# Start-up order of the latent projection: split first activation load, two token tiles interleaved chunk by chunk, and earlier turns of tiles 2 and 3

A Trainium2 kernel in raw Bass, reviewed for correctness before it was run.

## The reference

~~~python
import jax, jax.numpy as jnp
from jax import lax
import numpy as np
D_MODEL = 1024
BATCH = 1
SEQ = 1024
DEPTH = 1
DEC_BATCH = 8
DEC_SEQ = 8
PAST_LEN = 4096
PAGE_SIZE = 128
MLA_HEADS = 8
NOPE_DIM = 64
ROPE_DIM = 32
V_DIM = 64
Q_LORA = 384
KV_LORA = 256
MLA_WIDTH = MLA_HEADS * V_DIM
MLA_SCALE = (NOPE_DIM + ROPE_DIM) ** -0.5
ROPE_THETA = 10000.0
Q_BLOCK = 128
CONV_DIM = D_MODEL // 2
CONV_WIDTH = 3
MEM_LEN = 256
X_HEADS = 4
X_HEAD_DIM = 128
X_WIDTH = X_HEADS * X_HEAD_DIM
X_SCALE = X_HEAD_DIM ** -0.5
N_BRANCH = 3
NORM_EPS = 1e-6
DEEPNORM_ALPHA = (2 * DEPTH) ** 0.25
DEEPNORM_BETA = (8 * DEPTH) ** -0.25
NEG_INF = -1e30
SPLIT_SIZES = (Q_LORA, KV_LORA, ROPE_DIM, MLA_WIDTH,
               CONV_DIM, CONV_DIM, CONV_DIM, CONV_DIM,
               X_WIDTH, X_WIDTH, N_BRANCH * D_MODEL)
IN_COLS = int(sum(SPLIT_SIZES))
SPLIT_POINTS = tuple(int(v) for v in np.cumsum(SPLIT_SIZES)[:-1])
kernel_name = "hybrid_mla_shortconv_memxattn_step"
def _rms_norm(x, g):
    xf = x.astype(jnp.float32)
    y = xf * lax.rsqrt(jnp.mean(xf * xf, axis=-1, keepdims=True) + NORM_EPS)
    return (y * g.astype(jnp.float32)).astype(x.dtype)
def _layer_norm(x, g, b):
    xf = x.astype(jnp.float32)
    mu = jnp.mean(xf, axis=-1, keepdims=True)
    var = jnp.mean(jnp.square(xf - mu), axis=-1, keepdims=True)
    y = (xf - mu) * lax.rsqrt(var + NORM_EPS)
    return (y * g.astype(jnp.float32) + b.astype(jnp.float32)).astype(x.dtype)
def _rope(x, pos):
    half = ROPE_DIM // 2
    inv_freq = ROPE_THETA ** (-jnp.arange(half, dtype=jnp.float32) * (2.0 / ROPE_DIM))
    ang = pos.astype(jnp.float32)[:, None] * inv_freq[None, :]
    shape = (ang.shape[0],) + (1,) * (x.ndim - 3) + (half,)
    cos = jnp.cos(ang).reshape(shape)
    sin = jnp.sin(ang).reshape(shape)
    xf = x.astype(jnp.float32)
    x1, x2 = xf[..., :half], xf[..., half:]
    return jnp.concatenate([x1 * cos - x2 * sin, x1 * sin + x2 * cos], axis=-1).astype(x.dtype)
def _project(h, pos, w_in, q_norm_g, kv_norm_g, w_uq, w_uk):
    b, s, _ = h.shape
    (c_q, c_kv, k_r, z_mla, conv_b, conv_c, conv_h, z_conv,
     q_x, z_x, gates) = jnp.split(h @ w_in, SPLIT_POINTS, axis=-1)
    q = (_rms_norm(c_q, q_norm_g) @ w_uq).reshape(b, s, MLA_HEADS, NOPE_DIM + ROPE_DIM)
    q_lat = jnp.einsum("bshn,chn->bshc", q[..., :NOPE_DIM], w_uk)
    q_rope = _rope(q[..., NOPE_DIM:], pos)
    c_kv = _rms_norm(c_kv, kv_norm_g)
    k_r = _rope(k_r, pos)
    pre = conv_c * conv_h
    q_x = q_x.reshape(b, s, X_HEADS, X_HEAD_DIM)
    return q_lat, q_rope, c_kv, k_r, z_mla, conv_b, pre, z_conv, q_x, z_x, gates
def _latent_attention(q_lat, q_rope, ckv, kr, q_pos, k_pos):
    scores = (jnp.einsum("bqhc,btc->bhqt", q_lat, ckv)
              + jnp.einsum("bqhr,btr->bhqt", q_rope, kr)).astype(jnp.float32) * MLA_SCALE
    mask = k_pos[None, :] <= q_pos[:, None]
    scores = jnp.where(mask, scores, NEG_INF)
    p = jax.nn.softmax(scores, axis=-1).astype(ckv.dtype)
    return jnp.einsum("bhqt,btc->bqhc", p, ckv)
def _mla_prompt(q_lat, q_rope, c_kv, k_r, w_uv):
    b, s = q_lat.shape[:2]
    nb = s // Q_BLOCK
    pos = jnp.arange(s, dtype=jnp.int32)
    def to_blocks(t):
        return jnp.moveaxis(t.reshape((b, nb, Q_BLOCK) + t.shape[2:]), 1, 0)
    def one_block(args):
        ql, qr, qp = args
        return _latent_attention(ql, qr, c_kv, k_r, qp, pos)
    o = lax.map(one_block, (to_blocks(q_lat), to_blocks(q_rope), pos.reshape(nb, Q_BLOCK)))
    o = jnp.moveaxis(o, 0, 1).reshape(b, s, MLA_HEADS, KV_LORA)
    return jnp.einsum("bshc,chv->bshv", o, w_uv).reshape(b, s, MLA_WIDTH)
def _mla_sample(q_lat, q_rope, c_kv_new, k_r_new, cache_ckv, cache_kr, layer, page_table, w_uv):
    b, s = q_lat.shape[:2]
    past = page_table.shape[1] * PAGE_SIZE
    k_pos = jnp.arange(past + s, dtype=jnp.int32)
    q_pos = past + jnp.arange(s, dtype=jnp.int32)
    def one_seq(args):
        pt, ql, qr, cn, kn = args
        ckv = jnp.concatenate([cache_ckv[layer, pt].reshape(past, KV_LORA), cn], axis=0)
        kr = jnp.concatenate([cache_kr[layer, pt].reshape(past, ROPE_DIM), kn], axis=0)
        return _latent_attention(ql[None], qr[None], ckv[None], kr[None], q_pos, k_pos)[0]
    o = lax.map(one_seq, (page_table, q_lat, q_rope, c_kv_new, k_r_new))
    return jnp.einsum("bshc,chv->bshv", o, w_uv).reshape(b, s, MLA_WIDTH)
def _short_conv(pre, prev, conv_w):
    s = pre.shape[1]
    full = jnp.concatenate([prev, pre], axis=1)
    out = sum(conv_w[k] * full[:, k:k + s] for k in range(CONV_WIDTH))
    return out, full[:, -(CONV_WIDTH - 1):]
def _mem_kv(mem, w_mk, w_mv):
    b, m, _ = mem.shape
    return ((mem @ w_mk).reshape(b, m, X_HEADS, X_HEAD_DIM),
            (mem @ w_mv).reshape(b, m, X_HEADS, X_HEAD_DIM))
def _cross_attention(q_x, mem_k, mem_v):
    b, s = q_x.shape[:2]
    scores = jnp.einsum("bshd,bmhd->bhsm", q_x, mem_k).astype(jnp.float32) * X_SCALE
    p = jax.nn.softmax(scores, axis=-1).astype(mem_v.dtype)
    return jnp.einsum("bhsm,bmhd->bshd", p, mem_v).reshape(b, s, X_WIDTH)
def _merge(h, y_mla, z_mla, y_conv, z_conv, y_x, z_x, gates,
           w_p_mla, w_p_conv, w_p_x, w_o, ln_g, ln_b):
    b, s, d = h.shape
    g = jax.nn.sigmoid(gates.astype(jnp.float32)).astype(h.dtype).reshape(b, s, N_BRANCH, d)
    m = (g[:, :, 0] * ((y_mla * jax.nn.silu(z_mla)) @ w_p_mla)
         + g[:, :, 1] * ((y_conv * jax.nn.silu(z_conv)) @ w_p_conv)
         + g[:, :, 2] * ((y_x * jax.nn.silu(z_x)) @ w_p_x))
    return _layer_norm(DEEPNORM_ALPHA * h + m @ w_o, ln_g, ln_b)
def setup_inputs(seed: int = 0) -> dict:
    key = jax.random.key(seed)
    ks = iter(jax.random.split(key, 32))
    def nrm(shape, scale=1.0):
        return jax.random.normal(next(ks), shape, jnp.float32) * scale
    n_pages = PAST_LEN // PAGE_SIZE
    n_used = DEC_BATCH * n_pages
    n_pool = n_used + n_used // 4
    page_table = jax.random.permutation(next(ks), n_pool)[:n_used].reshape(DEC_BATCH, n_pages).astype(jnp.int32)
    L = DEPTH
    return {
        "x_prompt": nrm((BATCH, SEQ, D_MODEL)),
        "x_sample": nrm((DEC_BATCH, DEC_SEQ, D_MODEL)),
        "mem_prompt": nrm((BATCH, MEM_LEN, D_MODEL)),
        "cache_ckv": nrm((L, n_pool, PAGE_SIZE, KV_LORA)),
        "cache_kr": nrm((L, n_pool, PAGE_SIZE, ROPE_DIM)),
        "cache_conv": nrm((L, DEC_BATCH, CONV_WIDTH - 1, CONV_DIM)),
        "cache_mem_k": nrm((L, DEC_BATCH, MEM_LEN, X_HEADS, X_HEAD_DIM)),
        "cache_mem_v": nrm((L, DEC_BATCH, MEM_LEN, X_HEADS, X_HEAD_DIM)),
        "page_table": page_table,
        "w_in": nrm((L, D_MODEL, IN_COLS), D_MODEL ** -0.5),
        "q_norm_g": 1.0 + nrm((L, Q_LORA), 0.01),
        "kv_norm_g": 1.0 + nrm((L, KV_LORA), 0.01),
        "w_uq": nrm((L, Q_LORA, MLA_HEADS * (NOPE_DIM + ROPE_DIM)), Q_LORA ** -0.5),
        "w_uk": nrm((L, KV_LORA, MLA_HEADS, NOPE_DIM), KV_LORA ** -0.5),
        "w_uv": nrm((L, KV_LORA, MLA_HEADS, V_DIM), KV_LORA ** -0.5),
        "conv_w": nrm((L, CONV_WIDTH, CONV_DIM), CONV_WIDTH ** -0.5),
        "w_mk": nrm((L, D_MODEL, X_WIDTH), D_MODEL ** -0.5),
        "w_mv": nrm((L, D_MODEL, X_WIDTH), D_MODEL ** -0.5),
        "w_p_mla": nrm((L, MLA_WIDTH, D_MODEL), MLA_WIDTH ** -0.5),
        "w_p_conv": nrm((L, CONV_DIM, D_MODEL), CONV_DIM ** -0.5),
        "w_p_x": nrm((L, X_WIDTH, D_MODEL), X_WIDTH ** -0.5),
        "w_o": nrm((L, D_MODEL, D_MODEL), DEEPNORM_BETA * D_MODEL ** -0.5),
        "ln_g": 1.0 + nrm((L, D_MODEL), 0.01),
        "ln_b": nrm((L, D_MODEL), 0.01),
    }
def reference(x_prompt, x_sample, mem_prompt, cache_ckv, cache_kr, cache_conv, cache_mem_k,
              cache_mem_v, page_table, w_in, q_norm_g, kv_norm_g, w_uq, w_uk, w_uv, conv_w,
              w_mk, w_mv, w_p_mla, w_p_conv, w_p_x, w_o, ln_g, ln_b):
    pos_p = jnp.arange(x_prompt.shape[1], dtype=jnp.float32)
    pos_s = PAST_LEN + jnp.arange(x_sample.shape[1], dtype=jnp.float32)
    hp, hs = x_prompt, x_sample
    ckv_p, kr_p, conv_p, memk_p, memv_p, ckv_s, kr_s, conv_s = [], [], [], [], [], [], [], []
    for l in range(DEPTH):
        (q_lat, q_rope, c_kv, k_r, z_mla, conv_b, pre, z_conv,
         q_x, z_x, gates) = _project(hp, pos_p, w_in[l], q_norm_g[l], kv_norm_g[l], w_uq[l], w_uk[l])
        y_mla = _mla_prompt(q_lat, q_rope, c_kv, k_r, w_uv[l])
        zero_prev = jnp.zeros((hp.shape[0], CONV_WIDTH - 1, CONV_DIM), pre.dtype)
        conv_out, conv_state = _short_conv(pre, zero_prev, conv_w[l])
        mem_k, mem_v = _mem_kv(mem_prompt, w_mk[l], w_mv[l])
        y_x = _cross_attention(q_x, mem_k, mem_v)
        hp = _merge(hp, y_mla, z_mla, conv_b * conv_out, z_conv, y_x, z_x, gates,
                    w_p_mla[l], w_p_conv[l], w_p_x[l], w_o[l], ln_g[l], ln_b[l])
        ckv_p.append(c_kv); kr_p.append(k_r); conv_p.append(conv_state)
        memk_p.append(mem_k); memv_p.append(mem_v)
        (q_lat, q_rope, c_kv, k_r, z_mla, conv_b, pre, z_conv,
         q_x, z_x, gates) = _project(hs, pos_s, w_in[l], q_norm_g[l], kv_norm_g[l], w_uq[l], w_uk[l])
        y_mla = _mla_sample(q_lat, q_rope, c_kv, k_r, cache_ckv, cache_kr, l, page_table, w_uv[l])
        conv_out, conv_state = _short_conv(pre, cache_conv[l], conv_w[l])
        y_x = _cross_attention(q_x, cache_mem_k[l], cache_mem_v[l])
        hs = _merge(hs, y_mla, z_mla, conv_b * conv_out, z_conv, y_x, z_x, gates,
                    w_p_mla[l], w_p_conv[l], w_p_x[l], w_o[l], ln_g[l], ln_b[l])
        ckv_s.append(c_kv); kr_s.append(k_r); conv_s.append(conv_state)
    return (hp, hs,
            jnp.stack(ckv_p), jnp.stack(kr_p), jnp.stack(conv_p),
            jnp.stack(memk_p), jnp.stack(memv_p),
            jnp.stack(ckv_s), jnp.stack(kr_s), jnp.stack(conv_s))
_drawn_inputs = setup_inputs
def setup_inputs(seed=0):
    import zlib
    import numpy as np
    out = dict(_drawn_inputs(seed))
    spreads = {}
    factors = {'cache_ckv': 8.0,
     'cache_kr': 8.0,
     'cache_mem_k': 4.407,
     'cache_mem_v': 3.513,
     'q_norm_g': 8.0,
     'kv_norm_g': 5.642,
     'w_uq': 3.374,
     'w_uk': 3.754,
     'w_p_x': 3.294,
     'ln_g': 5.643,
     'ln_b': 5.817}
    for name, (base, spread) in spreads.items():
        noise = np.random.default_rng([zlib.crc32(name.encode()), seed]).standard_normal(out[name].shape)
        drawn = base * np.exp(spread * noise) if base else spread * noise
        out[name] = __import__('jax').numpy.asarray(drawn.astype(out[name].dtype))
    for name, factor in factors.items():
        out[name] = (out[name] * factor).astype(out[name].dtype)
    return out
~~~

## The kernel before

This version passed the check below.

Parts that the change does not touch are left out, as marked.

~~~python
from contextlib import ExitStack
import numpy as np
import concourse.bass as bass
from concourse import mybir
F32 = mybir.dt.float32
F32R = mybir.dt.float32r
I32 = mybir.dt.int32
ALU = mybir.AluOpType
ACT = mybir.ActivationFunctionType
AX = mybir.AxisListType.X
P = 128
BANK = 512
TOP = 229344
D = 1024
KT = D // P
SEQ, DECB, DECS, MEM = 1024, 8, 8, 256
CONV_W = 3
NS = DECB * DECS
T = SEQ + NS
NPT = SEQ // P
NT = NPT + 1
PAST, PAGE = 4096, 128
NPAGES = PAST // PAGE
H, NOPE, ROPE, VD = 8, 64, 32, 64
QK = NOPE + ROPE
HALF = ROPE // 2
QL, KVL = 384, 256
QT, CT = QL // P, KVL // P
MLAW, CONVD, XH, XD = H * VD, D // 2, 4, 128
XW = XH * XD
LAT = QL + KVL + ROPE
MLA_SCALE = float(QK) ** -0.5
X_SCALE = float(XD) ** -0.5
EPS = 1e-6
ALPHA = 2.0 ** 0.25
NEG = -1e30
C_ZM = LAT
C_B = C_ZM + MLAW
C_C = C_B + CONVD
C_H = C_C + CONVD
C_ZC = C_H + CONVD
C_QX = C_ZC + CONVD
C_ZX = C_QX + XW
C_G = C_ZX + XW
KV_EARLY, KV_MID, DEC_SPACE = 2, 3, 61088
PIECES = [(0, 384), (384, 352), (736, 352)]
NP = len(PIECES)
PW = T // 4
KH = KT // 2
B11, T1, T3, T4, T2, B21, B22 = range(7)
GW = PW // 2
def rows(i):
    return P if i < NPT else NS
def f32(ap):
# ... lines 55 to 65 left out
def project_latents(nc, ps, a, k, at):
    m = Map(nc, k["low"])
    xs, junk = m("p1_xs", [P, 2, D]), m("p1_junk", [P, QL])
    W = LAT + XW
    m = Map(nc, k["high"])
    RAW, CUT = 7, 256
    wr = m("p1_wr", [P, RAW, LAT])
    NW = 2 * KT
# ... lines 74 to 100 left out
    SETS = 8
    size = 4 * 4 * GW
    places = [at - (4 - z) * size for z in range(4)] + [k["qkv_at"] + z * size for z in range(3)] + [k["w_end"]]
    t_raw = [Map(nc, where)(f"p1_t_raw{z}", [P, 4, GW]) for z, where in enumerate(places)]
    assert k["qkv_at"] + 3 * size <= w_at + 8 * KT * LAT and k["w_end"] + size <= k["top"] - 4 * 3 * P
    NGR = 4 * KH
    def t_set(n):
        return (n % 4, n // 4) if n < NGR // 2 else (4 + n % 4, (n - NGR // 2) // 4)
    def t_place(n):
        return (n % (NGR // 2)) // 2, n // (NGR // 2), slice(n % 2 * GW, (n % 2 + 1) * GW)
    w_in = a["w_in"][0]
    with ExitStack() as c:
        sem = lambda n: k["sem"]("p1_" + n)
        x_stored = sem("x_stored")
        got, mean, root, rs, normed = sem("got"), sem("mean"), sem("root"), sem("rs"), sem("normed")
        kr_step, uq_step, w_split, kv_split, kv_low = (sem("kr_step"), sem("uq_step"), sem("w_split"), sem("kv_split"),
                                                       sem("kv_low"))
        consts = sem("consts")
        x_in = [sem("x_in0"), sem("x_in1")]
        w_got = [sem(f"w_in{j}") for j in range(RAW)]
        wl2_done = sem("wl2_done")
        turned, xh_done, xl_done = sem("turned"), sem("xh_done"), sem("xl_done")
        wh_done, wl_done = sem("wh_done"), sem("wl_done")
        lat_done, squared, kept = sem("lat_done"), sem("squared"), sem("kept")
        qx_done, qx_kept, zeroed = sem("qx_done"), sem("qx_kept"), sem("zeroed")
        t_step = sem("t_step")
        t_out = [sem(f"t_out{z}") for z in range(SETS)]
        block = c.enter_context(nc.Block())
        @block.sync
        def _(sp):
            sp.dma_start(k["ident"][:, :], a["ident"]).then_inc(consts, 16)
            def w_dma(u):
                if u >= RAW:
                    sp.wait_ge(wl_done, u - RAW + 1)
                    if u - RAW < KT:
                        sp.wait_ge(wl2_done, u - RAW + 1)
                src = w_in[u % KT * P:(u % KT + 1) * P]
# ... lines 138 to 140 left out
                z, _ = t_set(n)
                kt, pp, cols = t_place(n)
                cols = slice(pp * PW + cols.start, pp * PW + cols.stop)
                sp.wait_ge(t_step, 4 * (n + 1))
                sp.dma_start(k["t_kept"][:, :, kt, cols].rearrange("b p w -> p b w"), t_raw[z][:, :, :]
                             ).then_inc(t_out[z], 16)
            def b_store(n):
                blk, part, pp = n // 4, n // 2 % 2, n % 2
                kh, th = ((0, 0), (1, 0), (1, 1))[blk]
                tiles = -((2 * pp + th + 1) * -PW // P)
                sp.wait_ge((xh_done, xl_done)[part], tiles)
                src = (xh, xl)[part][:, kh * KH:(kh + 1) * KH, (2 * pp + th) * PW:(2 * pp + th + 1) * PW]
                sp.dma_start(k["x_kept"][(B11, B21, B22)[blk]][part][:, :, pp * PW:(pp + 1) * PW], f32(src)
                             ).then_inc(x_stored, 16)
            def x_dma(i):
                if i >= 2:
                    sp.wait_ge(turned, i - 1)
                src = a["x_prompt"][0, i * P:(i + 1) * P] if i < NPT else a["x_sample"].rearrange("b s d -> (b s) d")
                sp.dma_start(xs[0:rows(i), i % 2, :], src).then_inc(x_in[i % 2], 16)
            x_dma(0)
            for u in range(4):
                w_dma(u)
            x_dma(1)
            for u in range(4, KT):
                w_dma(u)
            for i in range(2, NT):
                x_dma(i)
                if i < 6:
                    w_dma(KT + 2 * i - 4)
                    w_dma(KT + 2 * i - 3)
                if 5 <= i < 8:
                    b_store(4 * (i - 5))
                    b_store(4 * (i - 5) + 2)
            sp.dma_start(k["uq"][:, :, :], a["w_uq"][0].rearrange("(t p) n -> p t n", p=P)).then_inc(k["uq_in"], 16)
            sp.dma_start(k["ukv"][:, 0], a["w_uk"][0].rearrange("(t p) h n -> p t (h n)", p=P)).then_inc(k["uq_in"], 16)
            sp.dma_start(k["ukv"][:, 1], a["w_uv"][0].rearrange("(t p) h n -> p t (h n)", p=P)).then_inc(k["uq_in"], 16)
            for n in range(4):
                t_store(n)
            sp.wait_ge(turned, NT)
            sp.dma_start(gq[:, :], a["q_norm_g"][0].rearrange("(t p) -> p t", p=P),
                         allow_slow_non_contiguous=True).then_inc(got, 16)
            sp.dma_start(gkv[:, :], a["kv_norm_g"].broadcast_to([P, KVL])).then_inc(got, 16)
            sp.wait_ge(wl_done, NW)
            sp.dma_start(k["cos"][:, :, :], a["cos"]).then_inc(got, 16)
            sp.dma_start(k["sin"][:, :, :], a["sin"]).then_inc(got, 16)
            sp.dma_start(k["causal"][:, :], a["causal"]).then_inc(got, 16)
            for n in range(4, NGR // 2):
                t_store(n)
            for n in range(1, 12, 2):
                b_store(n)
                if n >= 5:
                    t_store((NGR + n - 5) // 2)
            for n in range(NGR // 2 + 4, NGR):
                t_store(n)
            sp.wait_ge(x_stored, 16 * 12)
            for z in range(4, SETS):
                sp.wait_ge(t_out[z], 32)
        @block.tensor
        def _(pe):
            pe.wait_ge(consts, 16)
            def turn(i):
                r = rows(i)
                pe.wait_ge(x_in[i % 2], 16 * (i // 2 + 1))
                if i >= 2:
                    pe.wait_ge(xh_done, i - 1)
                    pe.wait_ge(xl_done, i - 1)
                for t in range(KT):
                    last = pe.transpose(ps[:, 2 * (i % 2) + t // 4, (t % 4) * P:(t % 4) * P + r],
                                        xs[0:r, i % 2, t * P:(t + 1) * P], k["ident"][0:r, 0:r])
                last.then_inc(turned, 1)
            def latents(i):
                r, b = rows(i), 4 + 2 * (i % 2)
                tok = slice(i * P, i * P + r)
                pe.wait_ge(xh_done, i + 1)
                pe.wait_ge(xl_done, i + 1)
                if i >= 2:
                    pe.wait_ge(kept, i - 1)
                for t in range(KT):
                    if i == 0:
                        for half_done in (wh_done, wl_done, wl2_done):
                            pe.wait_ge(half_done, t + 1)
                    for n, (x, w) in enumerate(((xh, whl), (xh, wll), (xl, whl))):
                        on = dict(start=(t == 0 and n == 0), stop=(t == KT - 1 and n == 2))
                        pe.matmul(ps[0:r, b, 0:QL], x[:, t, tok], w[:, t, 0:QL], **on)
                        last = pe.matmul(ps[0:r, b + 1, 0:LAT - QL], x[:, t, tok], w[:, t, QL:LAT], **on)
                last.then_inc(lat_done, 1)
            turn(0)
            turn(1)
            for i in range(NT):
                latents(i)
                if i + 2 < NT:
                    turn(i + 2)
            pe.wait_ge(xh_done, NT)
            pe.wait_ge(xl_done, NT)
            pe.wait_ge(wh_done, NW)
            pe.wait_ge(wl_done, NW)
            for h in range(XH):
                for n, (t0, tn) in enumerate(PIECES):
                    g = h * NP + n
                    if g >= 4:
                        pe.wait_ge(qx_kept, g - 3)
                    wc = slice(h * P, (h + 1) * P)
                    for t in range(KT):
                        for j, (w, x) in enumerate(((whq, xh), (whq, xl), (wlq, xh))):
                            last = pe.matmul(ps[:, g % 4, 0:tn], w[:, t, wc], x[:, t, t0:t0 + tn],
                                             start=(t == 0 and j == 0), stop=(t == KT - 1 and j == 2))
                    last.then_inc(qx_done, 1)
        @block.scalar
        def _(act):
            def x_hi(i):
                r = rows(i)
                act.wait_ge(turned, i + 1)
                src = ps[:, 2 * (i % 2):2 * (i % 2) + 2, :].rearrange("p b (j w) -> p (b j) w", w=P)
                nc.scalar.activation(xh[:, :, i * P:i * P + r], src[:, :, 0:r], ACT.Copy).then_inc(xh_done, 1)
            def w_hi(u):
                hi, _, t = halves(u)
                act.wait_ge(w_got[u % RAW], 16 * (u // RAW + 1))
                nc.scalar.activation(hi[:, t, :], wr[:, u % RAW, 0:width(u)], ACT.Copy).then_inc(wh_done, 1)
            def squares(i):
                r = rows(i)
                act.wait_ge(kept, i + 1)
                if i:
                    act.wait_ge(squared, 2 * i)
                nc.scalar.activation(junk[0:r, :], k["tok"][0:r, i, 0:QL], ACT.Square,
                                     accum_out=k["ssq"][0:r, i, 0:1]).then_inc(squared, 1)
                act.wait_ge(squared, 2 * i + 1)
                nc.scalar.activation(junk[0:r, 0:KVL], k["tok"][0:r, i, QL:QL + KVL], ACT.Square,
                                     accum_out=k["ssq"][0:r, i, 1:2]).then_inc(squared, 1)
            x_hi(0)
            for u in range(4):
                w_hi(u)
            x_hi(1)
            for u in range(4, KT):
                w_hi(u)
            act.wait_ge(zeroed, 2)
            for i in range(NT):
                if i + 2 < NT:
                    x_hi(i + 2)
                if i < 4:
                    w_hi(KT + 2 * i)
                    w_hi(KT + 2 * i + 1)
                squares(i)
            act.wait_ge(mean, 1)
            nc.scalar.activation(rt[:, :, :], ms[:, :, :], ACT.Sqrt).then_inc(root, 1)
            act.wait_ge(lat_done, NT)
            act.wait_ge(k["uq_in"], 48)
            for j in range(2):
                nc.scalar.activation(kvh[:, j], k["ukv"][:, j], ACT.Copy).then_inc(kv_split, 1)
            for h in range(XH):
                for n, (t0, tn) in enumerate(PIECES):
                    g = h * NP + n
                    act.wait_ge(qx_done, g + 1)
                    if h == 1 and n == 0:
                        for z in range(4):
                            act.wait_ge(t_out[z], 32)
# ... lines 296 to 301 left out
        def _(dve):
            dve.memset(k["ssq"][NS:P, NT - 1, :], 1.0).then_inc(zeroed, 2)
            def w_lo(t):
                dve.wait_ge(wh_done, t + 1)
                dve.tensor_tensor(wll[:, t, CUT:LAT], wr[:, t % RAW, CUT:LAT], f32(whl[:, t, CUT:LAT]), ALU.subtract
                                  ).then_inc(wl2_done, 1)
            def x_lo(i):
                r = rows(i)
                dve.wait_ge(xh_done, i + 1)
                src = ps[:, 2 * (i % 2):2 * (i % 2) + 2, :].rearrange("p b (j w) -> p (b j) w", w=P)
                tok = slice(i * P, i * P + r)
                dve.tensor_tensor(xl[:, :, tok], src[:, :, 0:r], f32(xh[:, :, tok]), ALU.subtract).then_inc(xl_done, 1)
            def make(n):
                z, again = t_set(n)
                kt, pp, cols = t_place(n)
                dve.wait_ge(xl_done, NT if pp else 5)
                if again:
                    dve.wait_ge(t_out[z], 16 * again)
                elif n < 4:
                    dve.wait_ge(wl_done, NW)
                by_block = lambda x: f32(x[:, :, :]).rearrange("p (k t) (z h w) -> p t k z h w", k=2, z=2, h=2)[
                    :, kt, :, pp, :, cols]
                f = t_raw[z]
                dve.tensor_tensor(f[:, :, :].rearrange("p (k h) w -> p k h w", k=2), by_block(xh), by_block(xl), ALU.add
                                  ).then_inc(t_step, 1)
                dve.wait_ge(t_step, 4 * n + 1)
                dve.tensor_tensor(f[:, 0:2, :], f[:, 1:4:2, :], f[:, 0:2, :], ALU.subtract).then_inc(t_step, 1)
                dve.wait_ge(t_step, 4 * n + 2)
                dve.tensor_tensor(f[:, 3, :], f[:, 3, :], f[:, 0, :], ALU.subtract).then_inc(t_step, 1)
                dve.wait_ge(t_step, 4 * n + 3)
                dve.tensor_tensor(f[:, 2, :], f[:, 2, :], f[:, 3, :], ALU.subtract).then_inc(t_step, 1)
            x_lo(0)
            for t in range(4):
                w_lo(t)
            x_lo(1)
            for t in range(4, KT):
                w_lo(t)
            for i in range(NT):
                r, b = rows(i), 4 + 2 * (i % 2)
                dve.wait_ge(lat_done, i + 1)
                dve.tensor_copy(k["tok"][0:r, i, 0:QL], ps[0:r, b, 0:QL])
                dve.tensor_copy(k["tok"][0:r, i, QL:LAT], ps[0:r, b + 1, 0:LAT - QL]).then_inc(kept, 1)
                if i + 2 < NT:
                    x_lo(i + 2)
                if i >= 5:
                    for n in (2 * (i - 5), 2 * (i - 5) + 1):
                        make(n)
            dve.wait_ge(squared, 2 * NT)
            for j, n in ((0, QL), (1, KVL)):
                last = dve.tensor_scalar(ms[:, :, j:j + 1], k["ssq"][:, :, j:j + 1], 1.0 / n, EPS, ALU.mult, ALU.add)
            last.then_inc(mean, 1)
            dve.wait_ge(root, 1)
            dve.reciprocal(rstd[:, :, :], rt[:, :, :]).then_inc(rs, 1)
            dve.wait_ge(rs, 1)
            dve.wait_ge(got, 80)
            for i in range(NT):
                r = rows(i)
                dve.tensor_scalar(tok[0:r, i, 0:QL], tok[0:r, i, 0:QL], rstd[0:r, i, 0:1], None, ALU.mult)
                dve.scalar_tensor_tensor(out=tok[0:r, i, QL:QL + KVL], in0=tok[0:r, i, QL:QL + KVL],
                                         scalar=rstd[0:r, i, 1:2], in1=gkv[0:r, :], op0=ALU.mult,
                                         op1=ALU.mult).then_inc(normed, 1)
# ... lines 363 to 391 left out
        def _(pool):
            for u in range(NW):
# ... lines 394 to 396 left out
                nc.gpsimd.tensor_tensor(lo[:, t, mine], wr[:, u % RAW, mine], f32(hi[:, t, mine]), ALU.subtract
                                        ).then_inc(wl_done, 1)
            pool.wait_ge(lat_done, NT)
            for j in range(2):
                pool.wait_ge(kv_split, j + 1)
                nc.gpsimd.tensor_tensor(kvl[:, j], k["ukv"][:, j], f32(kvh[:, j]), ALU.subtract).then_inc(kv_low, 1)
HEAD_PARTS = (2, 0, 3, 1)
def make_qkv(nc, ps, a, k, at):
# ... lines 405 to 420 left out
    LAST = NPT
    with ExitStack() as c:
# ... lines 423 to 452 left out
        def _(pe):
            def turn(p):
                i = order[p]
                r, s = rows(i), p % 2
                if p >= 2:
                    pe.wait_ge(ch_done, p - 1)
# ... lines 459 to 466 left out
            def queries(p):
                r, s = rows(order[p]), p % 2
                pe.wait_ge(ch_done, p + 1)
                pe.wait_ge(cl_done, p + 1)
# ... lines 471 to 500 left out
            def head_turn(n):
# ... lines 502 to 508 left out
                last.then_inc(h_turned, 1)
            turn(0)
            for p in range(LAST):
                turn(p + 1)
                queries(p)
                if p >= 4:
# ... lines 515 to 529 left out
        def _(act):
            def hi(p):
                i = order[p]
                r, s = rows(i), p % 2
                act.wait_ge(turned, p + 1)
                if p >= 2:
# ... lines 536 to 545 left out
            def keep_q(p):
                i = order[p]
                r = rows(i)
                act.wait_ge(q_done, p + 1)
                for half in range(2):
# ... lines 551 to 590 left out
        def _(dve):
            def lo(p):
                r, s = rows(order[p]), p % 2
                dve.wait_ge(ch_done, p + 1)
                if p >= 2:
# ... lines 596 to 603 left out
            def rope(p):
                i = order[p]
                r = rows(i)
                dve.wait_ge(q_kept, p + 1)
                if p:
# ... lines 609 to 639 left out
BLOCKS = [3, 0, 2, 1]
def prompt_attention(nc, ps, a, k, at):
# ... lines 642 to 646 left out
    PR, PT, LAG = 8, 4, 3
    QB = 2 * P
# ... lines 649 to 654 left out
    NB = len(blocks)
    units = [(h, 2 * j + e) for h, j in blocks for e in range(2)]
    NU = len(units)
    n_chunks = lambda n: units[n][1] // 4 + 1
    def turns(g):
        h = g // 4 + 1
        return [("turn", h, part) for part in ((1,), (2, 3), (0,), ())[g % 4]] if g < NB and h < H else []
    PAIRS = [[((0, 0), (0, 1)), ((0, 2), (0, 3))], [((1, 0), (2, 0))], [((2, 1), (2, 2))], [((3, 0), (3, 1))]]
    def pairs(g):
        if not 0 <= g < NB:
            return []
        return [[("chunk", g - g % 4 + b, m) for b, m in pair] for pair in PAIRS[g % 4]]
    def chunks(g):
        return [item for pair in pairs(g) for item in pair]
    by_pe = lambda g: [item for item in turns(g) if item[2] < 2]
    ring = []
    for g in range(NB + LAG):
        ring += chunks(g - LAG)[:2] + by_pe(g) + chunks(g - LAG)[2:]
    place = {r: p for p, r in enumerate(ring)}
    chunk_no = {r: c for c, r in enumerate([r for r in ring if r[0] == "chunk"])}
# ... lines 675 to 681 left out
    with ExitStack() as c:
# ... lines 683 to 690 left out
        def wait_out(eng, item):
            if item[0] == "turn":
                eng.wait_ge(lo_done, turn_no[item] + 1)
            else:
# ... lines 695 to 712 left out
        def _(pe):
            def turn(item):
                _, n, part = item
                p = place[item]
# ... lines 717 to 763 left out
            for g in range(NB + LAG):
                if g < NB:
                    scores(2 * g)
                if not pairs(g - LAG):
                    scores(2 * g + 1)
                    for item in by_pe(g):
                        turn(item)
                for x, pair in enumerate(pairs(g - LAG)):
                    for item in pair:
# ... lines 773 to 775 left out
                    if x == 0:
                        for item in by_pe(g):
                            turn(item)
                    for item in behind:
                        values(item)
# ... lines 781 to 784 left out
        def _(act):
# ... lines 786 to 814 left out
            for g in range(NB + LAG + 1):
                mine = [item for item in chunks(g - LAG) if chunk_no[item] % 2 == 0]
                if 1 <= g <= NB:
                    exp(2 * g - 1)
# ... lines 819 to 829 left out
        def _(dve):
# ... lines 831 to 864 left out
            for g in range(NB + LAG + 1):
                mine = [item for item in chunks(g - LAG) if chunk_no[item] % 2 == 1]
                if 1 <= g <= NB:
                    recip(2 * g - 2)
# ... lines 869 to 889 left out
G = NPAGES // 4
NG = DECB * G
S, LAG, AHEAD, NSC, IN_FLIGHT = 4, G, 6, G + 4, 4
ROWK, NH, NAT, RAWR = 8, NG // 2, 10, 4
RPP = PAGE // ROWK
def decode_space(nc, k, at):
# ... lines 896 to 898 left out
    e["mask"] = m("p5_mask", [H * DECS, DECB, NS])
    e["rows"] = m("p5_rows", [P, NH], I32)
    e["row_in"] = m("p5_row_in", [P, 1])
    e["raw_r"] = m("p5_rawr", [P, RAWR, ROWK * ROPE])
# ... lines 903 to 915 left out
KEYS_EARLY = (7, 11, 15, 19, 23, 27, 32, 32)
# ... lines 917 to 933 left out
def gather_pages(nc, a, e, h):
# ... lines 935 to 938 left out
    nc.gpsimd.indirect_dma_start(e["raw_c"][:, raw_slot(h), :, :].rearrange("p a c -> p (a c)"), None, rows_in,
                                 bass.IndirectOffsetOnAxis(e["rows"][:, h:h + 1], 0),
                                 bounds_check=RPP * a["cache_ckv"].shape[1] - 1).then_inc(e["raw_in"][raw_slot(h)], 16)
def gather_rotary(nc, a, e, h):
    rows_in = a["cache_kr"].rearrange("o n (p a) c -> (o n p) (a c)", a=ROWK)
    nc.gpsimd.indirect_dma_start(e["raw_r"][:, h % RAWR, :], None, rows_in,
                                 bass.IndirectOffsetOnAxis(e["rows"][:, h:h + 1], 0),
                                 bounds_check=RPP * a["cache_kr"].shape[1] - 1).then_inc(e["raw_r_in"][h % RAWR], 16)
def cross_prompt(nc, ps, a, k, at, e, clear_old):
    m = Map(nc, at)
    MT = MEM // P
# ... lines 950 to 954 left out
    PR = 4
# ... lines 956 to 963 left out
    KV_BANK, LAT_BANK, KT_BANK = ((7, 4), (5, 6)), (1, 2), (0, 3)
    units = [(4 * b + i, h) for b in range(NPT // 4) for h in range(XH) for i in range(4)]
    NU = len(units)
    k["y_x_rest"] = (*units[NU - 4], 5 + (NU // 4 - 1) % 2)
    with ExitStack() as c:
# ... lines 969 to 971 left out
        q_turned, q_kept, uk_turned, uk_kept = sem("q_turned"), sem("q_kept"), sem("uk_turned"), sem("uk_kept")
        lat_done, lat_kept = sem("lat_done"), sem("lat_kept")
        turned, kv_done, kv_kept = sem("turned"), sem("kv_done"), sem("kv_kept")
        mh_done, ml_done, wh_done, wk_low, wv_low = (sem("mh_done"), sem("ml_done"), sem("wh_done"), sem("wk_low"),
# ... lines 976 to 982 left out
        def _(sp):
            sp.dma_start(e["row_in"][:, :], a["row_in"]).then_inc(pages_in, 16)
            sp.dma_start(w[1][:, :, :], a["w_mv"][0].rearrange("(t p) n -> p t n", p=P)).then_inc(w_got, 16)
            for j in range(ROWK):
                src = a["page_table"].rearrange("b (q j) -> j (b q)", j=ROWK)[j:j + 1, :].broadcast_to([RPP, NH])
                sp.dma_start(e["rows"][RPP * j:RPP * (j + 1), :], src, allow_slow_non_contiguous=True).then_inc(pages_in, 16)
            sp.dma_start(e["mask"][:, :, :], a["new_mask"]).then_inc(got, 16)
            sp.wait_ge(lat_kept, 1)
# ... lines 991 to 1003 left out
        def _(pe):
            for t in range(KT):
# ... lines 1006 to 1008 left out
                if t % 2:
                    last.then_inc(turned, 1)
            def memory(kind, low, chunks):
                for t in chunks:
                    if t % 2 == 0:
                        pe.wait_ge(ml_done, 4 if kind else t // 2 + 1)
# ... lines 1015 to 1035 left out
            for t in range(CT):
                for half in range(2):
                    memory(1, wv_low, [2 + 2 * t + half])
                    for h in range(4 * half, 4 * half + 4):
                        last = pe.matmul(ps[:, LAT_BANK[t], h * NS:(h + 1) * NS], wukT[:, h, t * P:(t + 1) * P],
                                         qsT[:, h, :], start=True, stop=True)
            last.then_inc(lat_done, 1)
            pe.wait_ge(kv_kept, 2)
            for h in range(XH):
# ... lines 1045 to 1131 left out
        def _(dve):
# ... lines 1133 to 1161 left out
            dve.wait_ge(pages_in, 16 * (ROWK + 1))
            dve.tensor_scalar(e["rows"][:, :], e["rows"][:, :], float(RPP), e["row_in"][:, :], ALU.mult, ALU.add
                              ).then_inc(rows_done, 1)
            dve.wait_ge(lat_done, 1)
            for t in range(CT):
                last = dve.tensor_copy(by_seq(qlat[:, t]),
# ... lines 1168 to 1204 left out
X_AT = {(T4, 1): 0, (T4, 0): 1, (B22, 1): 2, (B22, 0): 3, (T2, 1): 4, (B21, 0): 5, (B21, 1): 6, (T3, 0): 7,
        (B11, 0): 8, (B11, 1): 9, (T1, 0): 10, (T1, 1): 11, (T2, 0): 12, (T3, 1): 13}
X_EARLY = [(T2, 1), (B21, 0), (B11, 0), (B11, 1), (T1, 1)]
X_PARTS = ((B11, T1, T2), (B21, T3), (B22, T4))
T_ORDER = (T1, T2, T3, T4)
X_BLOCK = 4 * KH * 2 * PW
# ... lines 1211 to 1213 left out
def load_x(sp, k, late, blk, part):
    sp.dma_start(f32(late["x"][blk][part][:, :, :]), k["x_kept"][blk][part]).then_inc(late["x_in"][blk], 16)
def split_high(nc, act, e, n):
    blk = T_ORDER[n]
    hi, lo = e["x"][blk]
    act.wait_ge(e["x_in"][blk], e["x_all"][blk])
    nc.scalar.activation(hi[:, :, :], f32(lo[:, :, :]), ACT.Copy).then_inc(e["t_high"], 1)
def split_low(dve, e, n):
# ... lines 1222 to 1224 left out
def late_space(nc, k, e, at, dec_at):
# ... lines 1226 to 1236 left out
    late["x"] = [[Map(nc, x_at + X_AT[blk, part] * X_BLOCK)(f"p7_x{blk}_{part}", [P, KH, 2 * PW], F32R)
                  for part in range(2)] for blk in range(7)]
    x_in = [k["sem"](f"p7_x_in{z}") for z in range(3)]
    late["x_in"] = {blk: x_in[z] for z, part in enumerate(X_PARTS) for blk in part}
    late["x_all"] = {blk: 16 * sum(1 if b in T_ORDER else 2 for b in part) for part in X_PARTS for blk in part}
    late["t_high"], late["t_low"] = k["sem"]("p7_t_high"), k["sem"]("p7_t_low")
# ... lines 1243 to 1251 left out
def decode_attention(nc, ps, a, k, at, e, late, clear_old):
    R = H * DECS
    HK = BANK // 2
    NB = KVL // 32
# ... lines 1256 to 1269 left out
    SIDE = 4
# ... lines 1271 to 1277 left out
    with ExitStack() as c:
# ... lines 1279 to 1310 left out
        def _(pe):
# ... lines 1312 to 1325 left out
            def scores(n, part):
# ... lines 1327 to 1336 left out
                for d in part:
                    for f in range(2):
                        for i in range(4):
                            rows = slice(32 * i, 32 * (i + 1))
                            last = pe.matmul(cols(i, f), q_rows[rows, b % 2, d, :],
                                             kT[rows, x:x + S, 2 * f:2 * f + 2, d, :], start=(d == 0), stop=False,
                                             tile_position=(32 * i, f * R))
# ... lines 1344 to 1600 left out
BRANCHES = (2, 0, 1)
# ... lines 1602 to 1610 left out
NGRP, NPROD, NW, RAW, RST = 24, 7, 3, 3, 7
X_OF = (B11, T1, T2, B21, T3, B22, T4)
A11, S1, S2, A12, S3, S4, A22 = range(NPROD)
NQ1 = NGRP * NPROD
NJ = 3 * KT
NQ = NQ1 + NJ
# ... lines 1617 to 1672 left out
def w_high(nc, act, e, q):
    wait_source(act, e, q)
    nc.scalar.activation(e["w"][:, q % NW, 0], w_source(e, q), ACT.Copy).then_inc(e["w_hi"], 1)
def w_low(nc, pool, e, q):
    pool.wait_ge(e["w_hi"], q + 1)
    nc.gpsimd.tensor_tensor(e["w"][:, q % NW, 1], w_source(e, q), f32(e["w"][:, q % NW, 0]), ALU.subtract
                            ).then_inc(e["w_lo"], 1)
def w_sum(dve, e, g, i):
    n = 2 * g
    first, second = e["sums"]
    if i == S1:
        wait_raw(dve, e, n + 1)
        wait_raw(dve, e, n)
        if g:
            dve.wait_ge(e["w_lo"], NPROD * (g - 1) + S3 + 1)
        op = dve.tensor_tensor(first[:, :, :], raw_half(e, n, 1), raw_half(e, n + 1, 1), ALU.add)
    elif i == S2:
        if g:
            dve.wait_ge(e["w_lo"], NPROD * (g - 1) + S4 + 1)
        dve.wait_ge(e["s_done"], 4 * g + 1)
        op = dve.tensor_tensor(second[:, :, :], first[:, :, :], raw_half(e, n, 0), ALU.subtract)
    elif i == S3:
        dve.wait_ge(e["w_lo"], NPROD * g + S1 + 1)
        dve.wait_ge(e["s_done"], 4 * g + 2)
        op = dve.tensor_tensor(first[:, :, :], raw_half(e, n, 0), raw_half(e, n, 1), ALU.subtract)
    else:
        dve.wait_ge(e["w_lo"], NPROD * g + S2 + 1)
        op = dve.tensor_tensor(second[:, :, :], raw_half(e, n + 1, 0), second[:, :, :], ALU.subtract)
    op.then_inc(e["s_done"], 1)
def wait_raw_free(sp, e, n):
# ... lines 1703 to 1705 left out
    if old < RU1:
        g = old // 2
        sp.wait_ge(e["s_done"], 4 * g + 3 + old % 2)
        sp.wait_ge(e["w_lo"], NPROD * g + (A22 if old % 2 else A11) + 1)
    else:
        sp.wait_ge(e["w_lo"], NQ1 + 2 * (old - RU1) + 2)
def cross_decode(nc, ps, a, k, at, e):
    m = Map(nc, e["kv_rest"])
    FIRST = KV_EARLY + KV_MID
# ... lines 1715 to 1717 left out
    MT = MEM // P
    R = P // XH
# ... lines 1720 to 1733 left out
    with ExitStack() as c:
# ... lines 1735 to 1763 left out
        def _(pe):
            def turn(b):
                pe.wait_ge(kv_in[b], 32)
                if b >= 2:
# ... lines 1768 to 1892 left out
def merge(nc, ps, a, k, e):
# ... lines 1894 to 1932 left out
    GATES = kinds.index("gate")
    n_slots = {"c": 0, "h": 1, "b": 1, "z": 2, "gate": 0}
    slot0 = [4 * sum(n_slots[kind] for kind in kinds[:g]) for g in range(NGRP)]
    USED = slot0[GATES]
    CHAIN = (0, 1, 0, 2, 0, 1, 0)
    STARTS = (A11, S1, A12)
# ... lines 1939 to 1951 left out
    NPC = NJ * NP
    BANK_OF = (0, 1, 6, 7, 4, 5, 2, 3)
    with ExitStack() as c:
# ... lines 1955 to 2001 left out
        def _(sp):
# ... lines 2003 to 2082 left out
            def r_dma(i):
                if i >= 2:
                    sp.wait_ge(h_done, i - 1)
                if i == NT - 1:
# ... lines 2087 to 2089 left out
                    return
                sp.dma_start(xr[0:rows(i), i % 2, :], x_src(i, "x_prompt", "x_sample")).then_inc(r_in[i % 2], 16)
            r_dma(0)
            r_dma(1)
            sp.wait_ge(ol_done, KT)
            sp.wait_ge(w_lo, NQ)
            sp.wait_ge(ml_done, KT)
            for t in range(KT):
# ... lines 2098 to 2101 left out
            for i in range(NT):
# ... lines 2103 to 2105 left out
                if i < NT - 1:
                    sp.dma_start(x_src(i, "y_p", "y_s"), hb[0:rows(i), i % 2, :]).then_inc(out[i % 2], 16)
            for part, half in two:
                sp.dma_start(x_src(NT - 1, "y_p", "y_s")[:, half], hb[part, (NT - 1) % 2, 0:BANK]
# ... lines 2110 to 2114 left out
        def _(pe):
            def product(g, i):
                q = NPROD * g + i
                if g == 0:
                    if X_OF[i] in T_ORDER:
                        pe.wait_ge(e["t_low"], T_ORDER.index(X_OF[i]) + 1)
                    else:
                        pe.wait_ge(e["x_in"][X_OF[i]], e["x_all"][X_OF[i]])
                if i == A11 and g >= 2:
                    pe.wait_ge(c21_kept, g - 1)
                elif i == S1 and g:
                    pe.wait_ge(added[2], g)
                elif i == S2:
                    pe.wait_ge(kept[0], g + 1)
                elif i == A12 and g:
                    pe.wait_ge(added[0], g)
                elif i == S3:
                    pe.wait_ge(kept[2], g + 1)
                elif i == S4:
                    pe.wait_ge(kept[1], g + 1)
                elif i == A22:
                    pe.wait_ge(added[1], g + 1)
                pe.wait_ge(w_hi, q + 1)
                pe.wait_ge(w_lo, q + 1)
                xh, xl = x[X_OF[i]]
                lo = banks(g, CHAIN[i]).start
# ... lines 2141 to 2150 left out
            for p in range(NJ):
                bi = p // KT
                q = NQ1 + p
                pe.wait_ge(w_hi, q + 1)
                pe.wait_ge(w_lo, q + 1)
                for n, (t0, tn) in enumerate(PIECES):
                    g = NP * p + n
# ... lines 2158 to 2209 left out
        def _(act):
            def keep(g, i):
                if g:
                    act.wait_ge(added[(0, 1, 2)[i]], g)
                nc.scalar.activation(temp[i][:, :, :], sums(g, CHAIN[i]), ACT.Copy).then_inc(kept[i], 1)
            def sigmoid(g, o):
                if kinds[g] not in ("z", "gate"):
# ... lines 2217 to 2288 left out
        def _(dve):
            def add(g, o):
                chain, i, part = ((2, A12, 0), (0, S3, 1), (1, S4, 2))[o]
                dve.wait_ge(prod_done, NPROD * g + i + 1)
                dve.wait_ge(kept[part], g + 1)
                wait_dest(dve, g, o)
                dve.tensor_tensor(dest(g, o), sums(g, chain), temp[part][:, :, :], ALU.add).then_inc(added[o], 1)
# ... lines 2296 to 2370 left out
            def lower(q):
                if NW <= q < NQ:
                    dve.wait_ge(w_hi, q + 1)
                    if q == NW:
                        dve.wait_ge(w_lo, NW)
                    dve.tensor_tensor(w[:, q % NW, 1], w_source(e, q), f32(w[:, q % NW, 0]), ALU.subtract
                                      ).then_inc(w_lo, 1)
            for z in range(2):
                last = dve.memset(pp[z][:, 0:2], 0.0)
# ... lines 2380 to 2501 left out
def hybrid_step(nc, a):
    with ExitStack() as c:
        ps = c.enter_context(nc.psum_tensor("ps", [P, 8, BANK], F32))
        keep = Map(nc, (nc.sbuf_base + 63) // 32 * 32)
        sems = []
        def sem(name):
            sems.append(nc.alloc_semaphore(name=name))
# ... lines 2509 to 2512 left out
        stored = [c.enter_context(nc.semaphore(f"stored{j}")) for j in range(5)]
        kv_early = [c.enter_context(nc.semaphore(f"kv_early{b}")) for b in range(KV_EARLY + KV_MID)]
        k = {"ident": keep("ident", [P, P]), "sem": sem, "stored": stored, "kv_early": kv_early}
        k["t_kept"] = nc.dram_tensor("t_kept", [4, P, KH, 2 * PW], F32).ap()
        k["x_kept"] = [[nc.dram_tensor(f"x_kept{x}_{j}", [P, KH, 2 * PW], F32).ap() for j in range(2)]
                       if x in (B11, B21, B22) else [None, k["t_kept"][x - 1]] for x in range(7)]
        k["g_kept"] = nc.dram_tensor("g_kept", [3, KT, P, T], F32).ap()
        k["u_kept"] = nc.dram_tensor("u_kept", [4, P, T], F32).ap()
        k["q_kept"] = nc.dram_tensor("q_kept", [DECB, 32, KVL // 32, H * DECS], F32).ap()
# ... lines 2522 to 2560 left out
def tables():
    pos = np.zeros((NT, P), np.float32)
    pos[:NPT] = np.arange(SEQ, dtype=np.float32).reshape(NPT, P)
    pos[NPT, :NS] = np.tile(PAST + np.arange(DECS, dtype=np.float32), DECB)
# ... lines 2565 to 2579 left out
_INS = ["x_prompt", "x_sample", "mem_prompt", "cache_ckv", "cache_kr", "cache_conv", "cache_mem_k", "cache_mem_v",
        "page_table", "w_in", "q_norm_g", "kv_norm_g", "w_uq", "w_uk", "w_uv", "conv_w", "w_mk", "w_mv", "w_p_mla",
        "w_p_conv", "w_p_x", "w_o", "ln_g", "ln_b"]
_OUTS = [("y_p", (1, SEQ, D)), ("y_s", (DECB, DECS, D)), ("new_ckv_p", (1, 1, SEQ, KVL)),
# ... lines 2584 to 2586 left out
def kernel(**inputs):
# ... lines 2588 to 2593 left out
    for name, x in arrays.items():
        a[name] = nc.dram_tensor(name, x.shape, mybir.dt.from_np(x.dtype), kind="ExternalInput").ap()
    for name, shape in _OUTS:
        a[name] = nc.dram_tensor(name, shape, F32, kind="ExternalOutput").ap()
# ... lines 2598 to 2601 left out
~~~

## The change

The first phase should start its matmuls sooner and keep TensorE busy while the weight chunks arrive. The first activation tile is loaded in two halves so its transposes can begin after the first half, and tile 1 is requested before any weight chunk. TensorE then runs tiles 0 and 1 together, one weight chunk at a time, and turns tiles 2 and 3 in between. ScalarE and VectorE split tiles 1 to 3 in the matching order, and from tile 4 on the old steady schedule continues.

~~~diff
--- before.py
+++ after.py
@@ -115,9 +115,9 @@
         got, mean, root, rs, normed = sem("got"), sem("mean"), sem("root"), sem("rs"), sem("normed")
         kr_step, uq_step, w_split, kv_split, kv_low = (sem("kr_step"), sem("uq_step"), sem("w_split"), sem("kv_split"),
                                                        sem("kv_low"))
         consts = sem("consts")
-        x_in = [sem("x_in0"), sem("x_in1")]
+        x_in, x_first = [sem("x_in0"), sem("x_in1")], sem("x_first")
         w_got = [sem(f"w_in{j}") for j in range(RAW)]
         wl2_done = sem("wl2_done")
         turned, xh_done, xl_done = sem("turned"), sem("xh_done"), sem("xl_done")
         wh_done, wl_done = sem("wh_done"), sem("wl_done")
@@ -155,14 +155,16 @@
             def x_dma(i):
                 if i >= 2:
                     sp.wait_ge(turned, i - 1)
                 src = a["x_prompt"][0, i * P:(i + 1) * P] if i < NPT else a["x_sample"].rearrange("b s d -> (b s) d")
-                sp.dma_start(xs[0:rows(i), i % 2, :], src).then_inc(x_in[i % 2], 16)
+                if i == 0:
+                    sp.dma_start(xs[:, 0, 0:D // 2], src[:, 0:D // 2]).then_inc(x_first, 16)
+                    sp.dma_start(xs[:, 0, D // 2:D], src[:, D // 2:D]).then_inc(x_in[0], 16)
+                else:
+                    sp.dma_start(xs[0:rows(i), i % 2, :], src).then_inc(x_in[i % 2], 16)
             x_dma(0)
-            for u in range(4):
-                w_dma(u)
             x_dma(1)
-            for u in range(4, KT):
+            for u in range(KT):
                 w_dma(u)
             for i in range(2, NT):
                 x_dma(i)
                 if i < 6:
@@ -199,36 +201,48 @@
         def _(pe):
             pe.wait_ge(consts, 16)
             def turn(i):
                 r = rows(i)
-                pe.wait_ge(x_in[i % 2], 16 * (i // 2 + 1))
+                if i == 0:
+                    pe.wait_ge(x_first, 16)
+                else:
+                    pe.wait_ge(x_in[i % 2], 16 * (i // 2 + 1))
                 if i >= 2:
                     pe.wait_ge(xh_done, i - 1)
                     pe.wait_ge(xl_done, i - 1)
                 for t in range(KT):
+                    if i == 0 and t == KT // 2:
+                        pe.wait_ge(x_in[0], 16)
                     last = pe.transpose(ps[:, 2 * (i % 2) + t // 4, (t % 4) * P:(t % 4) * P + r],
                                         xs[0:r, i % 2, t * P:(t + 1) * P], k["ident"][0:r, 0:r])
                 last.then_inc(turned, 1)
-            def latents(i):
+            def latents(i, chunks):
                 r, b = rows(i), 4 + 2 * (i % 2)
                 tok = slice(i * P, i * P + r)
-                pe.wait_ge(xh_done, i + 1)
-                pe.wait_ge(xl_done, i + 1)
-                if i >= 2:
-                    pe.wait_ge(kept, i - 1)
-                for t in range(KT):
+                if 0 in chunks:
+                    pe.wait_ge(xh_done, i + 1)
+                    pe.wait_ge(xl_done, i + 1)
+                    if i >= 2:
+                        pe.wait_ge(kept, i - 1)
+                for t in chunks:
                     if i == 0:
                         for half_done in (wh_done, wl_done, wl2_done):
                             pe.wait_ge(half_done, t + 1)
                     for n, (x, w) in enumerate(((xh, whl), (xh, wll), (xl, whl))):
                         on = dict(start=(t == 0 and n == 0), stop=(t == KT - 1 and n == 2))
                         pe.matmul(ps[0:r, b, 0:QL], x[:, t, tok], w[:, t, 0:QL], **on)
                         last = pe.matmul(ps[0:r, b + 1, 0:LAT - QL], x[:, t, tok], w[:, t, QL:LAT], **on)
-                last.then_inc(lat_done, 1)
+                if KT - 1 in chunks:
+                    last.then_inc(lat_done, 1)
             turn(0)
             turn(1)
-            for i in range(NT):
-                latents(i)
+            for t in range(KT):
+                latents(0, [t])
+                latents(1, [t])
+                if t == 3 or t == 5:
+                    turn(2 + (t - 3) // 2)
+            for i in range(2, NT):
+                latents(i, range(KT))
                 if i + 2 < NT:
                     turn(i + 2)
             pe.wait_ge(xh_done, NT)
             pe.wait_ge(xl_done, NT)
@@ -266,16 +280,17 @@
                 act.wait_ge(squared, 2 * i + 1)
                 nc.scalar.activation(junk[0:r, 0:KVL], k["tok"][0:r, i, QL:QL + KVL], ACT.Square,
                                      accum_out=k["ssq"][0:r, i, 1:2]).then_inc(squared, 1)
             x_hi(0)
-            for u in range(4):
+            w_hi(0)
+            x_hi(1)
+            for u in range(1, KT):
                 w_hi(u)
-            x_hi(1)
-            for u in range(4, KT):
-                w_hi(u)
+            x_hi(2)
+            x_hi(3)
             act.wait_ge(zeroed, 2)
             for i in range(NT):
-                if i + 2 < NT:
+                if 2 <= i < NT - 2:
                     x_hi(i + 2)
                 if i < 4:
                     w_hi(KT + 2 * i)
                     w_hi(KT + 2 * i + 1)
@@ -330,19 +345,20 @@
                 dve.tensor_tensor(f[:, 3, :], f[:, 3, :], f[:, 0, :], ALU.subtract).then_inc(t_step, 1)
                 dve.wait_ge(t_step, 4 * n + 3)
                 dve.tensor_tensor(f[:, 2, :], f[:, 2, :], f[:, 3, :], ALU.subtract).then_inc(t_step, 1)
             x_lo(0)
-            for t in range(4):
+            w_lo(0)
+            x_lo(1)
+            for t in range(1, KT):
                 w_lo(t)
-            x_lo(1)
-            for t in range(4, KT):
-                w_lo(t)
+            x_lo(2)
+            x_lo(3)
             for i in range(NT):
                 r, b = rows(i), 4 + 2 * (i % 2)
                 dve.wait_ge(lat_done, i + 1)
                 dve.tensor_copy(k["tok"][0:r, i, 0:QL], ps[0:r, b, 0:QL])
                 dve.tensor_copy(k["tok"][0:r, i, QL:LAT], ps[0:r, b + 1, 0:LAT - QL]).then_inc(kept, 1)
-                if i + 2 < NT:
+                if 2 <= i < NT - 2:
                     x_lo(i + 2)
                 if i >= 5:
                     for n in (2 * (i - 5), 2 * (i - 5) + 1):
                         make(n)
~~~

## The check

The check is the build for the chip, then a run in the instruction-level simulator with its race detector on. The run must end, and the outputs must be finite and agree with the reference within bounds. The ways it can end:

A. it passes
B. a data race: two accesses to the same memory (SBUF, PSUM or DRAM) that nothing orders, a PSUM bank conflict among them
C. a semaphore race: a wait that different increments can meet, or an increment or clear that is not ordered with a wait and can change what the wait sees
D. deadlock or hang: instructions wait on each other for ever, whether the build finds the cycle, the simulator stops, or the run times out
E. NaN or inf turns up in an output or on the way
F. wrong values: finite, but they differ from the reference by more than the check allows
G. a read of memory that was never written or still holds another tile's data, or an access out of bounds
H. the build refuses the kernel: no space, an operand or instruction that the hardware rules do not allow, or a check of the builder such as low-precision accumulation
I. the chip stops the program with an error

## The review, before the run

**First load.** `x_dma(0)` writes columns 0–511 with `x_first` and 512–1023 with `x_in[0]`. `turn(0)` waits `x_first` at 16, and `pe.wait_ge(x_in[0], 16)` stands before t = 4, whose slice starts at column 512. The halves have separate semaphores, so neither can stand in for the other.
- `x_in[0]` totals are 16, 32, 48, 64, 80 for tiles 0, 2, 4, 6, 8, which matches `16 * (i // 2 + 1)`.
- `x_dma(2)` waits `turned >= 1`. That follows both waits of `turn(0)`, so the slot and the count are ordered.

**PSUM banks.** Tile 0 accumulates in banks 4 and 5, tile 1 in 6 and 7, and turns use 0–3. The open groups and the transposes between their chunks never share a bank, so no start flag clears another group's written-bits (the Trainium skill, PSUM page).
- `start` is set only at t = 0, n = 0. `latents(0,[t])` and `latents(1,[t])` keep the old order of sums per tile.
- `turn(2)` at t = 3 rewrites banks 0/1 after `xh_done >= 1` and `xl_done >= 1`. `turn(3)` at t = 5 rewrites 2/3 after both reach 2.
- `latents(2)` waits `kept >= 1` before reusing 4/5, and `latents(3)` waits `kept >= 2` for 6/7.
- VectorE copies banks 4/5 after `lat_done >= 1`, while TensorE may still be in 6/7.

**Operand waits.** Tile 1 has no weight waits of its own, but `latents(0,[t])` waits `wh_done`, `wl_done` and `wl2_done` at t + 1 just before it on the same engine. `0 in chunks` makes the activation waits run once per tile. `KT - 1 in chunks` gives one `lat_done` per tile, nine in all.

**Trip counts.**
- Turns: 0, 1, then 2 and 3 from `2 + (t - 3) // 2`, then 4–8 from i = 2..6.
- `x_hi` and `x_lo`: 0, 1, 2, 3, then 4–8 under `2 <= i < NT - 2`. Each tile comes once and in order, so every count still names its tile.
- `w_hi` and `w_lo`: chunk 0, then 1–7. `w_hi(8..15)` is unchanged.

**Deadlock.** This deserves the least trust.
- `w_dma(7)` needs `wl_done` and `wl2_done` at 1. Those need only `x_hi(0)`, `w_hi(0)`, `x_lo(0)`, `w_lo(0)` and the Pool subtraction; none needs chunk 7.
- `x_lo(1)` before `w_lo(1)` needs `turn(1)`, whose load is now issued before all weights.
- `turn(2)` needs `x_dma(2)`, behind `w_dma(7)` only. `turn(3)` needs `x_dma(3)`, behind `w_dma(9)`, which asks for 3 low chunks. TensorE at t = 5 has already required 6.
- ScalarE holds at `x_hi(2)` and `x_hi(3)` only after `w_hi(7)`, so all eight chunks TensorE needs are already split high. VectorE has likewise finished `w_lo(7)`.
- `w_dma(15)` needs `wl_done >= 9`, hence `w_hi(8)`, which follows `x_hi(3)`. `turn(3)` depends on nothing later than `w_dma(9)`.
- `x_hi(4)` needs `turn(4)` after `latents(2)`, which needs tile 2 split and `kept >= 1`. ScalarE reaches it after `squares(1)`, which needs `kept >= 2`. VectorE gives both before `x_lo(4)`.

**Raw weight slots.** Slot reuse still waits for Pool and VectorE through `wl_done` and `wl2_done`. Both follow `wh_done`, so ScalarE's read is covered.

**Later users.** From i = 2 the three engines repeat the old order. The waits of `make`, `b_store` and `t_store` therefore name the same tiles, including `wl_done` at `NW` before `make` writes its first four sets.

**Build.** The slices are plain and the matmul shapes unchanged. One extra semaphore is allocated; the total cannot be read from the shown text, but the kernel has a `clear_old` mechanism. Values should not change.

Chances: A 0.92, B 0.02, C 0.01, D 0.02, E 0.00, F 0.01, G 0.00, H 0.02, I 0.00.
Forecast: A

## The result

The version passed the check. It also gave the right result on a Trainium2 chip.

## An earlier try

An earlier version of this change failed with a semaphore race:

~~~text
SemaphoreRace: PE (I-223) waits for semaphore $123 p1_x_in0 >= 16, which can be met by SP (I-98) (incremented it to 16) and also by SP (I-99) (incremented it to 32): on hardware the wait may pass after either.
~~~

From that version to this one:

~~~diff
--- before.py
+++ after.py
@@ -110,23 +110,19 @@
         return (n % (NGR // 2)) // 2, n // (NGR // 2), slice(n % 2 * GW, (n % 2 + 1) * GW)
     w_in = a["w_in"][0]
     with ExitStack() as c:
         sem = lambda n: k["sem"]("p1_" + n)
         x_stored = sem("x_stored")
         got, mean, root, rs, normed = sem("got"), sem("mean"), sem("root"), sem("rs"), sem("normed")
         kr_step, uq_step, w_split, kv_split, kv_low = (sem("kr_step"), sem("uq_step"), sem("w_split"), sem("kv_split"),
                                                        sem("kv_low"))
         consts = sem("consts")
-        x_in = [sem("x_in0"), sem("x_in1")]
-        def x_parts(i):
-            return [slice(0, D // 2), slice(D // 2, D)] if i == 0 else [slice(0, D)]
-        def x_need(i, part):
-            return 16 * (sum(len(x_parts(j)) for j in range(i % 2, i, 2)) + part + 1)
+        x_in, x_first = [sem("x_in0"), sem("x_in1")], sem("x_first")
         w_got = [sem(f"w_in{j}") for j in range(RAW)]
         wl2_done = sem("wl2_done")
         turned, xh_done, xl_done = sem("turned"), sem("xh_done"), sem("xl_done")
         wh_done, wl_done = sem("wh_done"), sem("wl_done")
         lat_done, squared, kept = sem("lat_done"), sem("squared"), sem("kept")
         qx_done, qx_kept, zeroed = sem("qx_done"), sem("qx_kept"), sem("zeroed")
         t_step = sem("t_step")
         t_out = [sem(f"t_out{z}") for z in range(SETS)]
         block = c.enter_context(nc.Block())
@@ -154,20 +150,23 @@
                 tiles = -((2 * pp + th + 1) * -PW // P)
                 sp.wait_ge((xh_done, xl_done)[part], tiles)
                 src = (xh, xl)[part][:, kh * KH:(kh + 1) * KH, (2 * pp + th) * PW:(2 * pp + th + 1) * PW]
                 sp.dma_start(k["x_kept"][(B11, B21, B22)[blk]][part][:, :, pp * PW:(pp + 1) * PW], f32(src)
                              ).then_inc(x_stored, 16)
             def x_dma(i):
                 if i >= 2:
                     sp.wait_ge(turned, i - 1)
                 src = a["x_prompt"][0, i * P:(i + 1) * P] if i < NPT else a["x_sample"].rearrange("b s d -> (b s) d")
-                for cols in x_parts(i):
-                    sp.dma_start(xs[0:rows(i), i % 2, cols], src[:, cols]).then_inc(x_in[i % 2], 16)
+                if i == 0:
+                    sp.dma_start(xs[:, 0, 0:D // 2], src[:, 0:D // 2]).then_inc(x_first, 16)
+                    sp.dma_start(xs[:, 0, D // 2:D], src[:, D // 2:D]).then_inc(x_in[0], 16)
+                else:
+                    sp.dma_start(xs[0:rows(i), i % 2, :], src).then_inc(x_in[i % 2], 16)
             x_dma(0)
             x_dma(1)
             for u in range(KT):
                 w_dma(u)
             for i in range(2, NT):
                 x_dma(i)
                 if i < 6:
                     w_dma(KT + 2 * i - 4)
                     w_dma(KT + 2 * i - 3)
@@ -197,24 +196,28 @@
                 t_store(n)
             sp.wait_ge(x_stored, 16 * 12)
             for z in range(4, SETS):
                 sp.wait_ge(t_out[z], 32)
         @block.tensor
         def _(pe):
             pe.wait_ge(consts, 16)
             def turn(i):
                 r = rows(i)
+                if i == 0:
+                    pe.wait_ge(x_first, 16)
+                else:
+                    pe.wait_ge(x_in[i % 2], 16 * (i // 2 + 1))
                 if i >= 2:
                     pe.wait_ge(xh_done, i - 1)
                     pe.wait_ge(xl_done, i - 1)
                 for t in range(KT):
-                    if t % (KT // len(x_parts(i))) == 0:
-                        pe.wait_ge(x_in[i % 2], x_need(i, t // (KT // len(x_parts(i)))))
+                    if i == 0 and t == KT // 2:
+                        pe.wait_ge(x_in[0], 16)
                     last = pe.transpose(ps[:, 2 * (i % 2) + t // 4, (t % 4) * P:(t % 4) * P + r],
                                         xs[0:r, i % 2, t * P:(t + 1) * P], k["ident"][0:r, 0:r])
                 last.then_inc(turned, 1)
             def latents(i, chunks):
                 r, b = rows(i), 4 + 2 * (i % 2)
                 tok = slice(i * P, i * P + r)
                 if 0 in chunks:
                     pe.wait_ge(xh_done, i + 1)
                     pe.wait_ge(xl_done, i + 1)
~~~

## Which parts matter

Each of these was run through the same check:

- the change without its part at lines 159 to 203 (from `sp.dma_start(xs[0:rows(i), i % 2, :], src).then_inc(x_in[i % 2], 16)`) of the kernel before: passed the check
- the change without its part at lines 211 to 230 (from `def latents(i):`) of the kernel before: passed the check

## Why

**The split first load decides the semaphore side.** In the earlier try, both halves of tile 0 incremented `x_in[0]`. The tool rejected it: TensorE's wait for 16 "can be met by SP (I-98) (incremented it to 16) and also by SP (I-99) (incremented it to 32)".

Nothing ordered the second load after that wait, so the count did not say which half had landed. The Trainium skill's DMA page gives the reason on hardware: two transfers in flight on one semaphore can fill each other's count.

The passing version gives the first half its own semaphore, `x_first`, and keeps the second on `x_in[0]`. `turn(0)` waits for `x_first` before column 0, and for `x_in[0]` at `if i == 0 and t == KT // 2:`, which is column 512. `x_in[0]` then runs 16, 32, 48, 64, 80 for tiles 0, 2, 4, 6, 8. `x_dma(2)` waits for `turned` at 1, which comes after both waits of `turn(0)`. Only one increment can therefore meet each wait.

**PSUM.** Line `r, b = rows(i), 4 + 2 * (i % 2)` puts tile 0 in banks 4 and 5 and tile 1 in banks 6 and 7. The turns use banks 0 to 3. Four accumulation groups, two for each tile, stay open across all eight chunks, but no two of them share a bank, so a `start` cannot clear another's written-bits. If both tiles had used one pair of banks, tile 1's `start` matmul would have overwritten tile 0's partial sum, and tile 0's next matmul would have added onto tile 1's (not run).

**Order across engines.** On TensorE, `turn(2)` follows chunk 3 and `turn(3)` follows chunk 5. On ScalarE, `x_hi(2)` and `x_hi(3)` follow `w_hi(7)`; on VectorE, `x_lo(2)` and `x_lo(3)` follow `w_lo(7)`. TensorE thus never needs a chunk whose split stands behind a tile that TensorE has yet to turn.

A slip here would be `x_hi(2)` placed before `w_hi(1)`. In code order, TensorE has `latents(0,[1])`, which waits for `wh_done` at 2, and `turn(2)` behind it. ScalarE would have `x_hi(2)`, which waits for `turned` at 3, and `w_hi(1)` behind it. Each would hold what the other waits for (not run).

The loads behind those turns are also safe. `x_dma(3)` stands after `w_dma(9)`, which needs three low chunks, and TensorE has already needed six before `turn(3)`.

**Tile 1's weights.** `latents(1, [t])` has no weight waits. They are supplied by `for half_done in (wh_done, wl_done, wl2_done):` in `latents(0, [t])`, just before it on the same engine.

**Partial versions.** The change without its part at lines 159 to 203 passed. The older load order, with tile 1 behind four weight chunks, therefore works with the new schedule. The change without its part at lines 211 to 230 also passed. The new ScalarE and VectorE order thus works with whole-tile `latents` as well. In that order `turn(3)` still precedes `latents(2)`, which is the first to wait for `kept`.

Correctness therefore does not rest on those two parts being taken together.

**Not settled.** The new TensorE order with the old ScalarE and VectorE order was not run. It is not stated whether the wait at `t == KT // 2` stayed in the first partial version; with a single load it would be redundant. No timing is shown, so the intended gain in speed is open.

## On a chip

The version also gave the right result on a Trainium2 chip, so little stays open about values. By the Trainium skill's DMA page, transfers may complete out of issue order, and one chip run tries only some of those timings; the separate semaphores in the code are what tie each wait to its own half of tile 0 in whatever order the halves land. Whether the new order is faster is shown by nothing above.

## The review in hindsight

The forecast of A was right. The step that mattered most was "The halves have separate semaphores, so neither can stand in for the other." The earlier try failed on exactly this point, and the review closed it from the code, adding that `x_dma(2)` waits for `turned` at 1, so the later counts on `x_in[0]` stay ordered.

The deadlock trace was also sound. It placed `x_hi(2)` and `x_hi(3)` after `w_hi(7)`, and put the loads for `turn(2)` and `turn(3)` behind `w_dma(7)` and `w_dma(9)`. The bank count, with tile 0 in 4 and 5, tile 1 in 6 and 7 and the turns in 0 to 3, agrees with the code.

One doubt left open, the total of semaphores after adding `x_first`, could not be read from the printed lines. The passing build settled it.

## What to carry to other kernels

When one load is split so that work can begin on its first part, give each part that is in flight together its own semaphore; a partial count on a semaphore shared between them does not say which part has landed. When a loop over tiles is interleaved chunk by chunk, check that the open accumulation groups that each begin with `start` use different banks or different quadrants of one bank. Then write out each engine's new order and confirm that no engine waits for a later tile ahead of work which the producer of that tile still needs.
